# A change to a kernel

A Trainium2 kernel in Tile. Each change is traced through the code before it is run; then its result is given, and at the end why.

## The inputs

From the reference program:

~~~python
D_MODEL = 2048
BATCH = 1
SEQ = 256
DEPTH = 1
DIFF_HEADS = 8
DIFF_D = 64
NSA_HEADS = 8
NSA_KV = 2
NSA_GROUP = NSA_HEADS // NSA_KV
NSA_DK = 128
NSA_DV = 128
CMP_LEN = 32
CMP_STRIDE = 16
CMP_HIDDEN = 256
SLC_LEN = 64
SLC_TOPK = 16
WINDOW = 512
N_BUCKETS = 32
MAX_DISTANCE = 128
D_FF = 5632
CONV_W = 3
Q_BLOCK = 128
EPS = 1e-6
NEG = -1e30
FORCE = 1e30
TINY = 1e-30
DIFF_QK = DIFF_HEADS * 2 * DIFF_D
DIFF_V = DIFF_HEADS * 2 * DIFF_D
NSA_Q = NSA_HEADS * NSA_DK
NSA_K = NSA_KV * NSA_DK
NSA_V = NSA_KV * NSA_DV
N_GATES = NSA_HEADS * 3
SPLIT_SIZES = (DIFF_QK, DIFF_QK, DIFF_V, NSA_Q, NSA_K, NSA_V, NSA_K, NSA_V, NSA_K, NSA_V, N_GATES)
IN_COLS = 2 * DIFF_QK + DIFF_V + NSA_Q + 3 * (NSA_K + NSA_V) + N_GATES
MIX_WIDTH = DIFF_HEADS * 2 * DIFF_D + NSA_HEADS * NSA_DV
N_MIXERS = 2
N_A_LAYERS = (DEPTH + N_MIXERS - 1) // N_MIXERS
N_B_LAYERS = DEPTH // N_MIXERS
HGRN_EXPAND = 128
HGRN_HEADS = D_MODEL // HGRN_EXPAND
HGRN_KEY_DIM = HGRN_HEADS * HGRN_EXPAND
def setup_inputs(seed=0):
    out = dict(first_inputs(seed))
    for name, value in second_inputs(seed + 1).items():
        if name != "x":
            out[name + "_2"] = value
    return out
def setup_inputs(seed=0):
    import zlib
    import numpy as np
    out = dict(_drawn_inputs(seed))
    spreads = {}
    factors = {'lambda_q2': 51.384,
     'cmp_pos_k': 8.0,
     'conv_b': 5.499,
     'hgrn_gnorm_2': 16.437,
     'norm_pre_mix_2': 3.585,
     'norm_post_mix_2': 4.931,
     'norm_pre_ffn_2': 4.331,
     'norm_post_ffn_2': 23.139}
    for name, (base, spread) in spreads.items():
        noise = np.random.default_rng([zlib.crc32(name.encode()), seed]).standard_normal(out[name].shape)
        drawn = base * np.exp(spread * noise) if base else spread * noise
        out[name] = __import__('jax').numpy.asarray(drawn.astype(out[name].dtype))
    for name, factor in factors.items():
        out[name] = (out[name] * factor).astype(out[name].dtype)
    return out
~~~

## The kernel

This version passes the check below. Parts that the changes do not touch are left out, as marked.

~~~python
import math
from collections import deque
from contextlib import ExitStack
import numpy as np
import concourse.bass as bass
import concourse.tile as tile
from concourse import mybir
from concourse._compat import with_exitstack
F32 = mybir.dt.float32
F32R = mybir.dt.float32r
I32 = mybir.dt.int32
AF = mybir.ActivationFunctionType
ALU = mybir.AluOpType
AX = mybir.AxisListType
P = 128
T = 256
D = 2048
KB = D // P
DFF = 5632
FB = DFF // P
EPS = 1e-6
NEG = -1e30
# ... lines 23 to 29 stand in the diff
LOAD_AHEAD = 4
# ... lines 31 to 34 left out
    return bass.AP(tensor=a.tensor, offset=a.offset + off, ap=[list(a.ap[0])] + [list(d) for d in dims])
class Background:
    def __init__(self):
        self.tasks = deque()
        self.count = 0
    def add(self, gen):
        self.tasks.append(gen)
    def step(self):
        for _ in range(len(self.tasks)):
# ... lines 44 to 49 left out
    def tick(self):
        self.count += 1
        if self.count % TICK == 0:
            self.step()
    def flush(self):
        while self.tasks:
            self.step()
class Permits:
    def __init__(self, n):
        self.free = n
    def enter(self, n=1):
        while self.free < n:
            yield
        self.free -= n
    def leave(self, n=1):
        self.free += n
class Operand:
    def __init__(self, hi, lo, ready=False):
        self.hi, self.lo = hi, lo
        self.ready = set(range(FB)) if ready else set()
class Weights:
    def __init__(self, nc, units, ws, wh, wl):
        self.nc, self.units = nc, units
        self.ws, self.wh, self.wl = ws, wh, wl
        self.cur = self.loaded = self.done = 0
        self.raw, self.hi, self.lo = {}, {}, {}
    def load(self, i):
        ap, nkb, ncols, _ = self.units[i]
        t = self.ws.tile([P, UNIT], F32, name="ws")
# ... lines 79 to 83 left out
        _, nkb, ncols, split = self.units[i]
# ... lines 85 to 89 left out
        src = self.raw[i]
        self.nc.scalar.activation(h, src, AF.Copy)
        self.nc.vector.tensor_tensor(l, src, h, op=ALU.subtract)
        self.hi[i], self.lo[i] = h, l
# ... lines 94 to 103 left out
    def take(self):
        i = self.cur
        self.cur += 1
        self.ahead(i)
        raw = self.raw.pop(i)
        if self.units[i][3]:
            return self.hi.pop(i), self.lo.pop(i)
        return raw, None
@with_exitstack
def two_blocks(ctx: ExitStack, tc: tile.TileContext, a: dict, out: bass.AP, dbg=None):
    nc = tc.nc
    bg = Background()
    const = ctx.enter_context(tc.tile_pool(name="const", bufs=1))
    small = ctx.enter_context(tc.tile_pool(name="small", bufs=4))
    ws_p = ctx.enter_context(tc.tile_pool(name="ws", bufs=5))
# ... lines 119 to 152 stand in the diff
    def plan_f(arr, idx, nkb=KB, step=8):
        for k in range(0, nkb, step):
            n = min(step, nkb - k)
            units.append((arr[idx, :, k:k + n, :], n, P, True))
    def plan_wave(arr):
        for k in range(KB):
            units.append((arr[:, k, :], WAVE, P, True))
    def plan_cmp(arr):
# ... lines 161 to 173 stand in the diff
            HSEQ.append(("v", h // 4))
        HSEQ += [(h, 0), (h, 1), (h, 2)]
# ... lines 176 to 185 stand in the diff
    for i in range(8):
# ... lines 187 to 203 stand in the diff
    n = 0
    for h, j in HSEQ[WAVE:]:
        if h == "v":
            plan_v(a["hv"][j], 512)
        else:
            plan_f(a["hin"], n)
            n += 1
# ... lines 211 to 223 stand in the diff
            later(nc.gpsimd.dma_start, t, a[name], lag=lag)
        else:
            nc.gpsimd.dma_start(t, a[name])
        return t
    def later(fn, *args, lag=1):
        def gen():
            for _ in range(lag):
# ... lines 231 to 237 stand in the diff
    f2conv = load_const("f2conv", [P, 2 * FB, 3], lag=60)
    lbr = load_const("lbr", [P, 2, KB], lag=4)
    lb = const.tile([P, 2, KB], F32, name="lb")
    lb1 = const.tile([P, 2, KB], F32, name="lb1")
    def lower_bounds():
# ... lines 243 to 249 left out
        nc.vector.tensor_scalar(lb1, lb, -1.0, 1.0, op0=ALU.mult, op1=ALU.add)
    ones = const.tile([P, P], F32, name="ones")
# ... lines 252 to 258 stand in the diff
        nc.tensor.matmul(ps, l, rh, start=False, stop=last)
    def need(src, k):
# ... lines 261 to 276 stand in the diff
        for k in range(KB):
            if before:
                before(k)
            h, l = W.take()
            need(src, k)
            for b in range(WAVE):
                if k == 0 and b % 2 == 0:
                    pss += mm_ps((0, T), (T, 2 * T))
                ps = pss[b]
                sh, sl, last = src.hi[:, k, :], src.lo[:, k, :], k == KB - 1
                nc.tensor.matmul(ps, h[:, b, :], sh, start=k == 0 and b % 2 == 0, stop=False, skip_group_check=True)
                nc.tensor.matmul(ps, h[:, b, :], sl, start=False, stop=False, skip_group_check=True)
                nc.tensor.matmul(ps, l[:, b, :], sh, start=False, stop=last, skip_group_check=True)
# ... lines 290 to 312 stand in the diff
        nc.vector.tensor_scalar(ms, ps2, scale, EPS, op0=ALU.mult, op1=ALU.add)
        r = small.tile([P, 2], F32, name=name + "_r")
        nc.gpsimd.tensor_tensor(r, ms, half, op=ALU.pow)
        return r
    def diagonals(r):
        dg = small.tile([P, 2, P], F32, name="dg", bufs=2)
        nc.vector.tensor_scalar(dg[:, 0, :], ident, r[:, 0:1], None, op0=ALU.mult)
        nc.scalar.activation(dg[:, 1, :], ident, AF.Copy, scale=r[:, 1:2])
        return dg
    def spread(dg):
# ... lines 323 to 328 stand in the diff
        for t in range(2):
            nc.scalar.activation(on[:, t, :], po[:, t * P:(t + 1) * P], AF.Square, accum_out=ss[:, t:t + 1])
        yield
        rs = rsqrt_of(ss, 1.0 / P, "head")
# ... lines 333 to 340 stand in the diff
        yield
        return pt
# ... lines 343 to 442 stand in the diff
        mhl = Operand(ac.tile([P, KB, T], F32R, name="mh"), ac.tile([P, KB, T], F32R, name="ml"))
        V = ac.tile([P, 2, sum(VW)], F32, name="V")
        kT = ac.tile([P, 2, 2, T], F32, name="kT")
# ... lines 446 to 460 left out
        bias = ac.tile([P, 16, T], F32, name="bias", tag="bias")
# ... lines 462 to 465 left out
        cm = cp.enter_context(tc.tile_pool(name="cm", bufs=1))
# ... lines 467 to 474 left out
        def setup_small():
# ... lines 476 to 491 left out
            nc.vector.tensor_scalar(lam, lam, LAM_INIT, None, op0=ALU.add)
# ... lines 493 to 499 stand in the diff
        def evac_cmp(i, g, ps):
            evac(kcs[:, i, g, :], ps)
        def gather_blocks(i):
            yield
            yield
            for g in range(2):
                b = cm.tile([P, 32, NCMP], F32, name="blk")
                cols = slice(g * NCMP, (g + 1) * NCMP)
                nc.vector.tensor_tensor(b, view(kcs[:, i, g, :], 0, [[1, 32], [16, NCMP]]),
                                        pos[:, i, :, None].to_broadcast([P, 32, NCMP]), op=ALU.add)
                yield
                nc.scalar.activation(bh[i][:, :, cols], b, AF.Copy)
                yield
                nc.vector.tensor_tensor(bl[i][:, :, cols], b, bh[i][:, :, cols], op=ALU.subtract)
                yield
            gathered.add(i)
        gathered = set()
        for i in range(2):
            for g in range(2):
# ... lines 519 to 528 stand in the diff
            for t in range(2):
                nc.scalar.activation(V[:, t, o:o + VW[c]], pss[t], AF.Copy, scale=fr.r[:, t:t + 1])
# ... lines 531 to 535 left out
            have_v.add(c)
# ... lines 537 to 542 stand in the diff
            for l in range(32):
                if l % 4 == 0:
                    h, lo = W.take()
# ... lines 546 to 552 left out
        at = hp.enter_context(tc.tile_pool(name="at", bufs=2))
        q3 = hp.enter_context(tc.tile_pool(name="q3", bufs=3))
        state = set()
        def finish_cmp():
            yield
            hg = at.tile([2 * NCMP, 2, T], F32, name="hg", bufs=1)
            nc.scalar.activation(hg, hps[:2 * NCMP, :].rearrange("p (a b) -> p a b", a=2), AF.Gelu_apprx_tanh)
# ... lines 560 to 573 stand in the diff
            nc.vector.tensor_copy(kcc, ps[:, :n])
            yield
            for g in range(2):
                ps = bg_ps()
                for b in range(2):
# ... lines 579 to 584 stand in the diff
        VD = [24 + 256 + P * i for i in range(4)] + [24 + 256 + 512 + 256 + P * i for i in range(4)]
        def softmax_stats(n):
            return (small.tile([P, n], F32, name="mx"), small.tile([P, n], F32, name="ng"),
                    small.tile([P, n], F32, name="sm"), small.tile([P, n], F32, name="rc"))
# ... lines 589 to 594 left out
        def split_out(kb, src, gain=1.0):
# ... lines 596 to 601 left out
        def nsa_head(i, q):
            g = i // 4
            bh = bias[:, 8 + i, :]
# ... lines 605 to 610 stand in the diff
                nc.tensor.matmul(psB[:, s * P:(s + 1) * P], q[:, :P], kT[:, s, g, :P], start=True, stop=True)
# ... lines 612 to 620 left out
            for s in range(2):
# ... lines 622 to 627 stand in the diff
                nc.scalar.activation(c_[:, t, :], c_[:, t, :], AF.Exp, bias=ng[:, t:t + 1])
# ... lines 629 to 643 left out
            for s in range(2):
                for t, (lo, hi) in enumerate(((0, P), (P, 384))):
                    nc.vector.tensor_scalar(s_[:, s, lo:hi], s_[:, s, lo:hi], rg[:, 1 + s, t:t + 1], None,
# ... lines 647 to 652 stand in the diff
                    src = s_[:, s, (0, P, T)[j]:(0, P, T)[j] + P]
                    nc.tensor.transpose(ps[:, j * P:(j + 1) * P], src, ident)
                nc.tensor.transpose(ps[:, 384:], pc[:, s, :], ident)
                d = at.tile([P, 512], F32, name="pT", bufs=4)
                if s == 0:
                    nc.scalar.activation(d, ps, AF.Copy)
# ... lines 659 to 665 stand in the diff
                nc.tensor.matmul(po, V[:, 0, o:o + P], pT[s][:, :T], start=s == 0, stop=False)
                nc.tensor.matmul(po[:, P:], V[:, 1, o:o + P], pT[s][:, T:384], start=False, stop=False)
            for t in range(2):
                nc.tensor.matmul(po[:, t * P:(t + 1) * P], vcc[:, g, :], pT[t][:NCMP, 384:], start=False,
# ... lines 670 to 679 stand in the diff
                nc.tensor.matmul(pss[m][:, P:384], qk[r, 0, P:], qk[r, 1, :], start=True, stop=True)
                nc.tensor.matmul(pss[m][:, :P], qk[r, 0, :P], qk[r, 1, :P], start=True, stop=True)
            yield
            mx, ng, sm, rc = softmax_stats(4)
            s_ = at.tile([P, 2, 384], F32, name="s_", bufs=3)
            for m in range(2):
# ... lines 686 to 691 stand in the diff
                    j = 2 * m + t
                    nc.scalar.activation(s_[:, m, lo:hi], s_[:, m, lo:hi], AF.Exp, bias=ng[:, j:j + 1],
                                         accum_out=sm[:, j:j + 1])
# ... lines 695 to 697 left out
            for t, (lo, hi) in enumerate(((0, P), (P, 384))):
                nc.vector.tensor_scalar(s_[:, 1, lo:hi], s_[:, 1, lo:hi], rc[:, 2 + t:3 + t], None, op0=ALU.mult)
# ... lines 700 to 712 stand in the diff
            nc.tensor.matmul(po[:, P:T], aT[:, P:T], V[:, 0, v], start=True, stop=False)
            nc.tensor.matmul(po[:, P:T], aT[:, T:384], V[:, 1, v], start=False, stop=True)
# ... lines 715 to 720 stand in the diff
            evac(q, ps, P ** -0.5)
            bg.add(nsa_head(i, q))
# ... lines 723 to 726 left out
        for i in range(8):
            if i in (1, 4, 5):
                c = {1: 1, 4: 2, 5: 3}[i]
                later(evac_v, v_chunk(hhl, VW[c]), c)
            later(start_nsa, i, block(hhl))
# ... lines 732 to 742 stand in the diff
            z0 = 1 if centred else 2
            zs = [fc.tile([P, T + 2], F32, name=f"z{i}") for i in range(3)]
            for z in zs:
                nc.vector.memset(z[:, 0:z0], 0.0)
                if centred:
# ... lines 748 to 773 stand in the diff
                nc.scalar.activation(s, u, AF.Silu if centred else AF.Gelu_apprx_tanh)
                gated[i // 2] = s
# ... lines 776 to 782 stand in the diff
                nc.vector.tensor_mul(u, gated.pop(f), u)
                yield
                yield
                nc.scalar.activation(ahl.hi[:, f, :], u, AF.Copy)
                yield
# ... lines 788 to 812 stand in the diff
        gn = hc.tile([P, 1], F32, name="gn")
# ... lines 814 to 817 left out
        def gate_in(h, j, ps, lag=1):
# ... lines 819 to 838 left out
        def recur(h):
# ... lines 840 to 844 left out
            ks = ht.tile([P, T], F32, name="ks")
# ... lines 846 to 852 left out
            def keys(m):
# ... lines 854 to 867 stand in the diff
                    nc.tensor.matmul(ps[:, t * P:(t + 1) * P], kk[:, t * P:(t + 1) * P],
# ... lines 869 to 872 left out
# ... lines 873 to 878 stand in the diff
                tot = nt
                yield
# ... lines 881 to 894 stand in the diff
# ... lines 895 to 898 left out
            pt = yield from head_norm(po, ht)
            while 1 not in inputs[h]:
# ... lines 901 to 906 stand in the diff
            nc.vector.tensor_tensor(mhl.lo[:, h, :], u, mhl.hi[:, h, :], op=ALU.subtract)
            mhl.ready.add(h)
# ... lines 909 to 915 left out
        for n, (h, j) in enumerate(HSEQ):
# ... lines 917 to 932 stand in the diff
    nf = np.maximum(n, 1).astype(np.float32)
# ... lines 934 to 946 left out
def _layout(v):
    def blocks(w, nkb=KB):
        return w.reshape(nkb, P, -1, P).transpose(2, 1, 0, 3)
    def rows(w):
        return w.reshape(-1, P, w.shape[-1]).transpose(1, 0, 2)
# ... lines 952 to 963 stand in the diff
    o["win_va"] = cols[:, :, :VW[0]]
# ... lines 965 to 970 left out
# ... lines 971 to 988 stand in the diff
    seq += [(h, 3) for h in range(KB - 4, KB)]
    hin = np.concatenate([parts[j][:, h, :] for h, j in seq], 1)
# ... lines 991 to 1003 stand in the diff
    from concourse.bass_utils import run_bass_kernel_spmd
    arrays = _layout({k: np.asarray(v) for k, v in inputs.items()})
    arrays.update(_constants())
# ... lines 1007 to 1015 stand in the diff
~~~

## The check

Each version is built for the chip and then run in the instruction-level simulator with its race detector on. The run must end, and the outputs must be finite and agree with the reference within bounds. A version can fail by a data race, a semaphore race, a deadlock, NaN or inf, wrong values, a read of memory that it has not written, or a refusal by the build. The simulator fills memory that was never written with NaN and refuses most reads of bytes that still belong to an earlier tile. Tile gives a tile its slot at its first write; tiles of one tag take their slots in the order in which the code first writes them, while other ready work may be reordered; a deadlock over slots is found when the kernel is built. The race detector takes semaphore waits and drains, with what follows from them, as order. Queue order serves between TensorE's matmuls and transposes, except in the row-tile case below; on another engine it does not order a compute instruction's write after an earlier compute instruction's read, whatever the distance. It also counts as data races, when nothing orders them, two engines on one PSUM bank and 32-partition quadrant, reads included; two matmuls from different row tiles of one tiling mode into one bank and quadrant; and two Pool instructions in which different Q7 cores both read or both write the same 16 partitions, the cores being counted from each operand's start partition. A wait on an engine's compute instruction covers its earlier compute instructions. Most reads of SBUF or PSUM bytes last written under another tensor's name are refused, padding included.

## Change 1, to the kernel above

~~~diff
--- before.py
+++ after.py
@@ -23,7 +23,8 @@
 TINY = 1e-30
 LAM_INIT = 0.8 - 0.6 * math.exp(-0.3 * 0)
 NCMP = 15
-WAVE = 6
+WAVE = 8
+CH = 512
 UNIT = 1024
 VW = [408, 384, 384, 384]
 LEVELS = [1, 2, 4, 8, 16, 32, 64]
@@ -119,34 +120,37 @@
     wh_p = ctx.enter_context(tc.tile_pool(name="wh", bufs=3))
     wl_p = ctx.enter_context(tc.tile_pool(name="wl", bufs=3))
     act_p = ctx.enter_context(tc.tile_pool(name="acts", bufs=1))
-    ps_mm = ctx.enter_context(tc.tile_pool(name="ps_mm", bufs=3, space=bass.MemoryType.PSUM))
-    ps_bg = ctx.enter_context(tc.tile_pool(name="ps_bg", bufs=5, space=bass.MemoryType.PSUM))
+    ps_mm = ctx.enter_context(tc.tile_pool(name="ps_mm", bufs=4, space=bass.MemoryType.PSUM))
+    ps_bg = ctx.enter_context(tc.tile_pool(name="ps_bg", bufs=4, space=bass.MemoryType.PSUM))
     dram = ctx.enter_context(tc.tile_pool(name="dram", bufs=1, space=bass.MemoryType.DRAM))
     ctx.enter_context(tc.manual_schedule())
     mm_use = {}
-    mm_free = [3]
-    lent = [0]
+    mm_free = Permits(4)
+    banks = Permits(4)
+    lend = [0, False]
     def mm_ps(*cuts):
-        left = [len(cuts), mm_free]
-        if not mm_free[0] and lent[0]:
-            lent[0] -= 1
-            left[1] = None
-            t = bg_ps()
+        if not mm_free.free and lend[0] and banks.free:
+            t, owner = bg_ps(), banks
         else:
-            while not mm_free[0]:
+            while not mm_free.free:
                 assert bg.tasks
                 bg.step()
-            mm_free[0] -= 1
-            t = ps_mm.tile([P, 512], F32, name="mm")
+            t, owner = ps_mm.tile([P, 512], F32, name="mm"), mm_free
+        owner.free -= 1
+        if owner is banks:
+            lend[0] -= 1
         views = [t[:, a:b] for a, b in cuts]
+        left = [len(cuts), owner]
         for v in views:
             mm_use[id(v)] = (v, left)
         return views
     def evacuated(v):
         left = mm_use.pop(id(v))[1]
         left[0] -= 1
-        if left[1]:
-            left[1][0] += not left[0]
+        if not left[0]:
+            left[1].free += 1
+            if left[1] is banks and lend[1]:
+                lend[0] += 1
     def bg_ps():
         return ps_bg.tile([P, 512], F32, name="bg")
     units = []
@@ -161,13 +165,11 @@
         for l in range(0, 32, 4):
             units.append((arr[:, l:l + 4, :], 4, 2 * P, True))
     def plan_v(arr, width):
-        for k in range(0, KB, 2):
+        for k in range(0, arr.shape[1], 2):
             units.append((arr[:, k:k + 2, :], 2, width, True))
-    def plan_d(arr, idx):
-        k = 0
-        for n in (8, 8, 7, 7, 7, 7):
-            units.append((arr[idx, :, k:k + n, :], n, P, True))
-            k += n
+    def plan_t(arr):
+        for k in range(KB):
+            units.append((arr[:, k, :], 2, CH, True))
     HSEQ = []
     for h in range(KB):
         if h % 4 == 0:
@@ -176,10 +178,8 @@
         if h < KB - 4:
             HSEQ.append((h, 3))
     HSEQ += [(h, 3) for h in range(KB - 4, KB)]
-    HSEQ = HSEQ[1:8] + HSEQ[:1] + HSEQ[8:]
+    HSEQ = HSEQ[1:9] + HSEQ[:1] + HSEQ[9:]
     plan_wave(a["win_w"])
-    for i in range(2):
-        plan_f(a["win_f"], i)
     plan_v(a["win_va"], VW[0])
     plan_cmp(a["cw1k"])
     plan_cmp(a["cw1v"])
@@ -187,17 +187,17 @@
         if i in (1, 4, 5):
             plan_v(a["win_vb"][{1: 0, 4: 1, 5: 2}[i]], 384)
         for j in range(3):
-            plan_f(a["win_f"], 2 + 3 * i + j)
+            plan_f(a["win_f"], 3 * i + j)
     def plan_out(w, rest):
-        plan_wave(w)
-        for i in range(KB - WAVE):
-            plan_f(rest, i)
+        plan_t(w)
+        for c in range(2):
+            plan_v(rest[c], CH)
     def plan_ffn(w, up, down):
         plan_wave(w)
         for i in range(2 * FB - WAVE):
             plan_f(up, i)
-        for i in range(KB):
-            plan_d(down, i)
+        for c in range(4):
+            plan_v(down[c], CH)
     plan_out(a["wout_w"], a["wout"])
     plan_ffn(a["wup_w"], a["wup"], a["wdown"])
     plan_wave(a["hin_w"])
@@ -211,13 +211,14 @@
     plan_out(a["hout_w"], a["hout"])
     plan_ffn(a["f2in_w"], a["f2in"], a["f2out"])
     W = Weights(nc, units, ws_p, wh_p, wl_p)
-    x = act_p.tile([P, KB, T], F32, name="x")
-    def slot(s, name, dtype=F32R):
-        return act_p.tile([P, KB, T], dtype, name=name, tag=s)
+    x = act_p.tile([P, 2, D], F32, name="x")
+    def slot(s, name, shape=(P, KB, T), dtype=F32R):
+        return act_p.tile(list(shape), dtype, name=name, tag=s)
     W.load(0)
     W.loaded = 1
-    for k, n in ((0, 1), (1, 1), (2, 2), (4, 4), (8, 4), (12, 4)):
-        nc.scalar.dma_start(x[:, k:k + n, :], a["xT"][:, k:k + n, :])
+    xv = a["x"].rearrange("(t p) d -> p t d", t=2)
+    for o, n in ((0, 128), (128, 384), (512, 512), (1024, 1024)):
+        nc.scalar.dma_start(x[:, :, o:o + n], xv[:, :, o:o + n])
     def load_const(name, shape, dtype=F32, lag=0):
         t = const.tile(shape, dtype, name="c_" + name)
         if lag:
@@ -231,7 +232,7 @@
                 yield
             fn(*args)
         bg.add(gen())
-    gains = load_const("gains", [P, 8, KB])
+    gains = load_const("gains", [P, 4, KB])
     ident = load_const("ident", [P, P])
     convw = load_const("convw", [P, 2 * FB, 3], lag=60)
     convb = load_const("convb", [P, 2 * FB], lag=60)
@@ -252,7 +253,7 @@
     nc.vector.memset(ones, 1.0)
     half = const.tile([P, 2], F32, name="half")
     nc.vector.memset(half, -0.5)
-    G_PRE1, G_POST1, G_PREF1, G_POSTF1, G_PRE2, G_POST2, G_PREF2, G_POSTF2 = range(8)
+    G_PRE1, G_PREF1, G_PRE2, G_PREF2 = range(4)
     def mm3(ps, h, l, rh, rl, first, last):
         nc.tensor.matmul(ps, h, rh, start=first, stop=False)
         nc.tensor.matmul(ps, h, rl, start=False, stop=False)
@@ -261,16 +262,14 @@
         while k not in src.ready:
             assert bg.tasks
             bg.step()
-    def block(src, nkb=KB):
+    def block(src):
         ps, = mm_ps((0, T))
-        k = 0
-        for n in ([8, 8] if nkb == KB else [8, 8, 7, 7, 7, 7]):
-            h, l = W.take()
-            for j in range(n):
-                need(src, k)
-                mm3(ps, h[:, j, :], l[:, j, :], src.hi[:, k, :], src.lo[:, k, :], k == 0, k == nkb - 1)
-                k += 1
-                bg.tick()
+        for k in range(KB):
+            if k % 8 == 0:
+                h, l = W.take()
+            need(src, k)
+            mm3(ps, h[:, k % 8, :], l[:, k % 8, :], src.hi[:, k, :], src.lo[:, k, :], k == 0, k == KB - 1)
+            bg.tick()
         return ps
     def wave(src, before=None, after=None):
         pss = []
@@ -290,23 +289,33 @@
                 bg.tick()
                 if b == 2 and after:
                     after(k)
-        lent[0] = 2
+        lend[0] = 2
         return pss
-    def v_chunk(src, width):
+    def mm3_t(ps, src, k, t, h, l, first, last):
+        xh, xl = src.hi[:, k, t * P:(t + 1) * P], src.lo[:, k, t * P:(t + 1) * P]
+        nc.tensor.matmul(ps, xh, h, start=first, stop=False)
+        nc.tensor.matmul(ps, xh, l, start=False, stop=False)
+        nc.tensor.matmul(ps, xl, h, start=False, stop=last)
+        for _ in range(2):
+            bg.tick()
+    def v_chunk(src, width, nkb=KB):
         pss = [mm_ps((0, width))[0] for _ in range(2)]
-        for u in range(KB // 2):
+        for k in range(nkb):
+            if k % 2 == 0:
+                h, l = W.take()
+            need(src, k)
+            for t, ps in enumerate(pss):
+                mm3_t(ps, src, k, t, h[:, k % 2, :], l[:, k % 2, :], k == 0, k == nkb - 1)
+        return pss
+    def wave_t(src):
+        pss = [[mm_ps((0, CH))[0] for _ in range(2)] for _ in range(2)]
+        for k in range(KB):
             h, l = W.take()
-            for j in range(2):
-                k = 2 * u + j
-                for t, ps in enumerate(pss):
-                    xh = src.hi[:, k, t * P:(t + 1) * P]
-                    xl = src.lo[:, k, t * P:(t + 1) * P]
-                    nc.tensor.matmul(ps, xh, h[:, j, :], start=k == 0, stop=False)
-                    nc.tensor.matmul(ps, xh, l[:, j, :], start=False, stop=False)
-                    nc.tensor.matmul(ps, xl, h[:, j, :], start=False, stop=k == KB - 1)
-                bg.tick()
-                bg.tick()
-                bg.tick()
+            need(src, k)
+            for c in range(2):
+                for t in range(2):
+                    mm3_t(pss[c][t], src, k, t, h[:, c, :], l[:, c, :], k == 0, k == KB - 1)
+        lend[0] = 2
         return pss
     def rsqrt_of(ps2, scale, name):
         ms = small.tile([P, 2], F32, name=name + "_ms")
@@ -323,6 +332,10 @@
         ps = bg_ps()[:, :T]
         nc.tensor.matmul(ps, ones, dg.rearrange("p a b -> p (a b)"), start=True, stop=True)
         return ps
+    def total(ss, name):
+        s2 = small.tile([P, 2], F32, name=name)
+        nc.vector.tensor_reduce(s2, ss, axis=AX.X, op=ALU.add)
+        return s2
     def head_norm(po, pool):
         ss = small.tile([P, 2], F32, name="hss")
         on = pool.tile([P, 2, P], F32, name="on")
@@ -333,8 +346,10 @@
         yield
         for t in range(2):
             nc.scalar.activation(on[:, t, :], po[:, t * P:(t + 1) * P], AF.Copy, scale=rs[:, t:t + 1])
+        banks.leave()
         yield
         yield
+        yield from banks.enter()
         pt = bg_ps()[:, :T]
         for t in range(2):
             nc.tensor.transpose(pt[:, t * P:(t + 1) * P], on[:, t, :], ident)
@@ -343,100 +358,89 @@
     class Front:
         def __init__(self, g, h):
             self.g, self.h = g, h
-            self.ps = bg_ps()
-            self.sq = {}
+            self.ss = small.tile([P, 2, 4], F32, name="fss")
             self.R = self.r = None
         def make(self, k):
+            ps = bg_ps()[:, :T]
+            for t in range(2):
+                nc.tensor.transpose(ps[:, t * P:(t + 1) * P], x[:, t, k * P:(k + 1) * P], ident)
             gk = gains[:, self.g, k:k + 1]
-            nc.scalar.activation(self.h.hi[:, k, :], x[:, k, :], AF.Copy, scale=gk)
-            nc.vector.scalar_tensor_tensor(self.h.lo[:, k, :], x[:, k, :], gk, self.h.hi[:, k, :],
+            nc.scalar.activation(self.h.hi[:, k, :], ps, AF.Copy, scale=gk)
+            nc.vector.scalar_tensor_tensor(self.h.lo[:, k, :], ps, gk, self.h.hi[:, k, :],
                                            op0=ALU.mult, op1=ALU.subtract)
-            self.sq[k] = small.tile([P, T], F32, name="sq", bufs=3)
-            nc.scalar.activation(self.sq[k], x[:, k, :], AF.Square)
             self.h.ready.add(k)
-        def stat(self, k):
-            sq = self.sq.pop(k)
-            for t in range(2):
-                nc.tensor.matmul(self.ps[:, t:t + 1], sq[:, t * P:(t + 1) * P], ones[:, 0:1],
-                                 start=k == 0 and t == 0, stop=k == KB - 1, skip_group_check=True)
+        def squares(self, c):
+            for t in range(2):
+                sq = small.tile([P, CH], F32, name="sq", bufs=2)
+                nc.scalar.activation(sq, x[:, t, c * CH:(c + 1) * CH], AF.Square, accum_out=self.ss[:, t, c:c + 1])
         def factor(self):
-            self.r = rsqrt_of(self.ps[:, 0:2], 1.0 / D, "front")
+            self.r = rsqrt_of(total(self.ss, "fs"), 1.0 / D, "front")
             self.dg = diagonals(self.r)
         def finish(self):
             self.R = fr_p.tile([P, T], F32, name="R")
             nc.scalar.activation(self.R, spread(self.dg), AF.Copy)
     fr_p = ctx.enter_context(tc.tile_pool(name="fr", bufs=2))
     class Back:
-        def __init__(self, g, yg):
-            self.g, self.yg = g, yg
-            self.acc = fr_p.tile([P, T], F32, name="acc", bufs=1)
-        def evac(self, m, ps):
-            gm = gains[:, self.g, m:m + 1]
-            if m == 0:
-                nc.scalar.activation(self.acc, ps, AF.Square)
-                nc.scalar.activation(self.yg[:, m, :], ps, AF.Copy, scale=gm)
-                evacuated(ps)
-                return
-            sq = small.tile([P, T], F32, name="sq", bufs=3)
-            nc.scalar.activation(sq, ps, AF.Square)
-            nc.scalar.activation(self.yg[:, m, :], ps, AF.Copy, scale=gm)
+        def __init__(self, name, yg):
+            self.yg = yg
+            self.gb = slot("B", "gb", (P, D), F32)
+            g = a[name]
+            nc.gpsimd.dma_start(self.gb, bass.AP(tensor=g.tensor, offset=g.offset, ap=[[0, P], [1, D]]))
+            self.ss = small.tile([P, 2, 4], F32, name="bss")
+        def square(self, c, t, ps):
+            sq = small.tile([P, CH], F32, name="sq", bufs=2)
+            nc.scalar.activation(sq, ps, AF.Square, accum_out=self.ss[:, t, c:c + 1])
+        def gain(self, c, t, ps):
+            cols = slice(c * CH, (c + 1) * CH)
+            nc.vector.tensor_mul(self.yg[:, t, cols], ps, self.gb[:, cols])
             evacuated(ps)
-            if m < KB - 1:
-                nc.vector.tensor_add(self.acc, self.acc, sq)
-            else:
-                self.last = sq
-            if m == KB - 2:
-                later(self.partial, lag=2)
-        def sums(self, s, first):
-            for t in range(2):
-                nc.tensor.matmul(self.ps[:, t:t + 1], s[:, t * P:(t + 1) * P], ones[:, 0:1],
-                                 start=first and t == 0, stop=not first, skip_group_check=True)
-        def partial(self):
-            self.ps = bg_ps()
-            self.sums(self.acc, True)
-        def factor(self):
-            self.sums(self.last, False)
-            return spread(diagonals(rsqrt_of(self.ps[:, 0:2], 1.0 / D, "back")))
-        def residual(self, R, k, n):
-            y = self.yg[:, k:k + n, :]
-            nc.vector.tensor_tensor(y, y, R[:, None, :].to_broadcast([P, n, T]), op=ALU.mult)
-            nc.vector.tensor_add(x[:, k:k + n, :], x[:, k:k + n, :], y)
-    GROUPS = {0: 1, 1: 1, 2: 2, 4: 2, 6: 2, 8: 2, 10: 2, 12: 2, 14: 2}
-    def boundary(back, g, h):
-        R = back.factor() if back else None
+        def evac(self, c, pss):
+            for t, ps in enumerate(pss):
+                self.square(c, t, ps)
+                self.gain(c, t, ps)
+        def factor(self, pss):
+            for t, ps in enumerate(pss):
+                self.square(3, t, ps)
+            self.r = rsqrt_of(total(self.ss, "bs"), 1.0 / D, "back")
+        def residual(self, o, n):
+            for t in range(2):
+                xs = x[:, t, o:o + n]
+                nc.vector.scalar_tensor_tensor(xs, self.yg[:, t, o:o + n], self.r[:, t:t + 1], xs,
+                                               op0=ALU.mult, op1=ALU.add)
+    def boundary(back, pss, g, h):
         fr = Front(g, h)
-        made = [0]
-        def upto(k):
-            while made[0] <= min(k, KB - 1):
-                m = made[0]
-                if m in GROUPS and back:
-                    back.residual(R, m, GROUPS[m])
-                fr.make(m)
-                made[0] += 1
+        if back:
+            back.factor(pss)
+            back.residual(0, P)
+            for t in range(2):
+                back.gain(3, t, pss[t])
+        for k in range(2):
+            if back and k:
+                back.residual(k * P, P)
+            fr.make(k)
+        def before(k):
+            if back and k % 2 == 0 and k < KB - 2:
+                back.residual((k + 2) * P, 2 * P)
         def after(k):
-            if k == 0:
-                fr.stat(0)
-            if k < KB - 1:
-                fr.stat(k + 1)
+            if k < KB - 2:
+                fr.make(k + 2)
+            c = {2: 0, 6: 1, 10: 2, 13: 3}.get(k)
+            if c is not None:
+                fr.squares(c)
             if k == KB - 2:
                 fr.factor()
             if k == KB - 1:
                 fr.finish()
-        pss = wave(h, lambda k: upto(k + 2), after)
-        return fr, pss
-    def out_blocks(src, g, pool, tag):
-        pss = wave(src)
-        back = Back(g, pool.tile([P, KB, T], F32, name="yg", tag=tag))
-        for m, ps in enumerate(pss):
-            later(back.evac, m, ps)
-        for m in range(WAVE, KB):
-            ps = block(src)
-            if m < KB - 1:
-                later(back.evac, m, ps)
-            else:
-                bg.flush()
-                back.evac(m, ps)
-        return back
+        return fr, wave(h, before, after)
+    def out_chunks(src, name, pool, tag):
+        pss = wave_t(src)
+        back = Back(name, pool.tile([P, 2, D], F32, name="yg", tag=tag))
+        for c in range(2):
+            later(back.evac, c, pss[c])
+        later(back.evac, 2, v_chunk(src, CH))
+        pss = v_chunk(src, CH)
+        bg.flush()
+        return back, pss
     with ExitStack() as ph:
         ac = ph.enter_context(tc.tile_pool(name="ac", bufs=1))
         hhl = Operand(slot("A", "hh"), slot("B", "hl"))
@@ -493,7 +497,7 @@
             nc.vector.tensor_scalar(g08, subln, 1.0 - LAM_INIT, None, op0=ALU.mult)
             lower_bounds()
         later(setup_small, lag=24)
-        fr, pss = boundary(None, G_PRE1, hhl)
+        fr, pss = boundary(None, None, G_PRE1, hhl)
         def evac(dst, ps, scale=1.0):
             nc.vector.scalar_tensor_tensor(dst, ps, scale, fr.R, op0=ALU.mult, op1=ALU.mult)
             evacuated(ps)
@@ -519,10 +523,11 @@
                 later(evac_cmp, i, g, pss[2 * i + g])
         for g in range(2):
             later(evac, kT[:, 0, g, :], pss[4 + g])
-        bg.add(gather_blocks(0))
-        for g in range(2):
-            later(evac, kT[:, 1, g, :], block(hhl))
-        bg.add(gather_blocks(1))
+            later(evac, kT[:, 1, g, :], pss[6 + g])
+        def gather_all():
+            for i in range(2):
+                yield from gather_blocks(i)
+        bg.add(gather_all())
         have_v = set()
         def evac_v(pss, c):
             o = sum(VW[:c])
@@ -537,6 +542,7 @@
         later(evac_v, v_chunk(hhl, VW[0]), 0)
         while len(gathered) < 2:
             bg.step()
+        lend[0] = 0
         hps, = mm_ps((0, 512))
         for i in range(2):
             o = hps[:2 * NCMP, i * T:(i + 1) * T]
@@ -560,14 +566,17 @@
             evacuated(hps)
             yield
             yield
+            yield from banks.enter()
             ps = bg_ps()
             n = 2 * NCMP
             for i in range(4):
                 nc.tensor.transpose(ps[:, i * n:(i + 1) * n], hg[:, i // 2, (i % 2) * P:(i % 2 + 1) * P], ident[:n, :n])
             hT = at.tile([P, 2, 2, n], F32, name="hT", bufs=1)
             nc.scalar.activation(hT, ps[:, :4 * n].rearrange("p (a b c) -> p a b c", a=2, b=2), AF.Copy)
-            yield
-            yield
+            banks.leave()
+            yield
+            yield
+            yield from banks.enter()
             ps = bg_ps()
             for b in range(2):
                 nc.tensor.matmul(ps[:, :n], cw2[:, 0, b, :], hT[:, 0, b, :], start=b == 0, stop=b == 1)
@@ -579,6 +588,7 @@
                     nc.tensor.matmul(ps[:NCMP, :P], hT[:, 1, b, g * NCMP:(g + 1) * NCMP],
                                      cw2[:, 1, b, :], start=b == 0, stop=b == 1)
                 nc.vector.tensor_copy(vcc[:, g, :], ps[:NCMP, :P])
+            banks.leave()
             state.add("cmp")
         bg.add(finish_cmp())
         VS = {0: 24, 1: 24 + 256 + 512}
@@ -605,6 +615,7 @@
             while "cmp" not in state:
                 yield
             yield from heads.enter()
+            yield from banks.enter(2)
             psA, psB = bg_ps(), bg_ps()
             for s in range(2):
                 nc.tensor.matmul(psA[:, s * T:(s + 1) * T], q[:, P:], kT[:, s, g, :], start=True, stop=True)
@@ -622,6 +633,7 @@
                 score_max(s_[:, s, :P], psB[:, s * P:(s + 1) * P], bh[:, P:], mx[:, 2 + 2 * s:3 + 2 * s])
                 score_max(s_[:, s, P:], psA[:, s * T:(s + 1) * T], bh, mx[:, 3 + 2 * s:4 + 2 * s])
             nc.vector.tensor_scalar(ng, mx, -1.0, None, op0=ALU.mult)
+            banks.leave(2)
             yield
             pc = pcs[i % 2]
             for t in range(2):
@@ -647,6 +659,7 @@
                                             op0=ALU.mult)
             yield
             pT = []
+            yield from banks.enter(2)
             for s in range(2):
                 ps = bg_ps()
                 for j in range(3):
@@ -659,7 +672,9 @@
                 else:
                     nc.vector.tensor_copy(d, ps)
                 pT.append(d)
-            yield
+            banks.leave(2)
+            yield
+            yield from banks.enter()
             po = bg_ps()[:, :T]
             for s in range(2):
                 o = VS[g] + s * P
@@ -670,10 +685,12 @@
                                  stop=t == 1)
             yield
             yield from split_out(2 * i, po)
+            banks.leave()
             heads.leave()
         def diff_head(i, qk):
             bh = bias[:, i, :]
             yield from heads.enter()
+            yield from banks.enter(2)
             pss = [bg_ps() for _ in range(2)]
             for m in range(2):
                 r = slice(64 * m, 64 * m + 64)
@@ -686,6 +703,7 @@
                 score_max(s_[:, m, :P], pss[m][:, :P], bh[:, P:], mx[:, 2 * m:2 * m + 1])
                 score_max(s_[:, m, P:], pss[m][:, P:384], bh, mx[:, 2 * m + 1:2 * m + 2])
             nc.vector.tensor_scalar(ng, mx, -1.0, None, op0=ALU.mult)
+            banks.leave(2)
             yield
             for m in range(2):
                 for t, (lo, hi) in enumerate(((0, P), (P, 384))):
@@ -700,13 +718,16 @@
                 nc.vector.scalar_tensor_tensor(s_[:, 0, lo:hi], s_[:, 0, lo:hi], rc[:, t:t + 1], s_[:, 1, lo:hi],
                                                op0=ALU.mult, op1=ALU.add)
             yield
+            yield from banks.enter()
             ps = bg_ps()
             for j in range(3):
                 o = (0, P, T)[j]
                 nc.tensor.transpose(ps[:, j * P:(j + 1) * P], s_[:, 0, o:o + P], ident)
             aT = at.tile([P, 512], F32, name="pT", bufs=4)
             nc.scalar.activation(aT[:, :384], ps[:, :384], AF.Copy)
-            yield
+            banks.leave()
+            yield
+            yield from banks.enter()
             po = bg_ps()
             v = slice(VD[i], VD[i] + P)
             nc.tensor.matmul(po[:, :P], aT[:, :P], V[:, 0, v], start=True, stop=True)
@@ -715,6 +736,7 @@
             yield
             pt = yield from head_norm(po, at)
             yield from split_out(2 * i + 1, pt, g08)
+            banks.leave()
             heads.leave()
         def start_nsa(i, ps):
             q = q3.tile([P, T], F32, name="nq")
@@ -732,11 +754,11 @@
             qk = q3.tile([P, 2, T], F32, name="dqk")
             later(start_diff, i, block(hhl), qk, 0)
             later(start_diff, i, block(hhl), qk, 1)
-        back = out_blocks(mhl, G_POST1, ac, "bias")
+        back, pss = out_chunks(mhl, "g_post1", ac, "bias")
         hp.close()
         hhl = Operand(slot("A", "hh"), slot("B", "hl"))
-        fr, pss = boundary(back, G_PREF1, hhl)
-    def ffn(hhl, fr, pss, cw, cb, centred, gp):
+        fr, pss = boundary(back, pss, G_PREF1, hhl)
+    def ffn(hhl, fr, pss, cw, cb, centred, post):
         with ExitStack() as ph:
             fc = ph.enter_context(tc.tile_pool(name="fc", bufs=1))
             ft = ph.enter_context(tc.tile_pool(name="ft", bufs=4))
@@ -748,26 +770,29 @@
                     nc.vector.memset(z[:, T + 1:], 0.0)
             ahl = Operand(fc.tile([P, FB, T], F32R, name="ah"), fc.tile([P, FB, T], F32R, name="al"))
             gated = {}
+            lend[:] = 3, True
             def conv(i, ps):
-                z = zs[i % 3]
+                while not zs:
+                    yield
+                z = zs.pop()
                 nc.vector.tensor_tensor(z[:, z0:z0 + T], ps, fr.R, op=ALU.mult)
                 evacuated(ps)
+                yield
                 u = ft.tile([P, T], F32, name="u")
-                taps = [(0, 0), (1, 1), (2, 2)]
-                j, o = taps[2]
                 if cb is not None:
-                    nc.vector.tensor_scalar(u, z[:, o:o + T], cw[:, i, j:j + 1], cb[:, i:i + 1],
-                                            op0=ALU.mult, op1=ALU.add)
+                    nc.scalar.activation(u, z[:, 2:2 + T], AF.Identity, scale=cw[:, i, 2:3], bias=cb[:, i:i + 1])
                 else:
-                    nc.vector.tensor_scalar(u, z[:, o:o + T], cw[:, i, j:j + 1], None, op0=ALU.mult)
-                for j, o in taps[:2]:
-                    nc.vector.scalar_tensor_tensor(u, z[:, o:o + T], cw[:, i, j:j + 1], u,
+                    nc.scalar.activation(u, z[:, 2:2 + T], AF.Copy, scale=cw[:, i, 2:3])
+                yield
+                for j in range(2):
+                    nc.vector.scalar_tensor_tensor(u, z[:, j:j + T], cw[:, i, j:j + 1], u,
                                                    op0=ALU.mult, op1=ALU.add)
+                zs.append(z)
                 return u
             def gate_task(i, ps, lag=1):
                 for _ in range(lag):
                     yield
-                u = conv(i, ps)
+                u = yield from conv(i, ps)
                 yield
                 yield
                 s = ft.tile([P, T], F32, name="s", bufs=2)
@@ -776,7 +801,7 @@
             def up_task(i, ps, lag=1):
                 for _ in range(lag):
                     yield
-                u = conv(i, ps)
+                u = yield from conv(i, ps)
                 f = i // 2
                 while f not in gated:
                     yield
@@ -788,25 +813,23 @@
                 nc.vector.tensor_tensor(ahl.lo[:, f, :], u, ahl.hi[:, f, :], op=ALU.subtract)
                 ahl.ready.add(f)
             for i in range(WAVE):
-                bg.add((up_task if i % 2 else gate_task)(i, pss[i], 1 + i))
+                bg.add((up_task if i % 2 else gate_task)(i, pss[i], 1 + 6 * (i // 2) + i % 2))
             for i in range(WAVE, 2 * FB):
                 bg.add((up_task if i % 2 else gate_task)(i, block(hhl)))
-            back = Back(gp, slot("A", "yg", F32))
-            for m in range(KB):
-                ps = block(ahl, FB)
-                if m < KB - 1:
-                    later(back.evac, m, ps)
-                else:
-                    bg.flush()
-                    back.evac(m, ps)
-        return back
-    back = ffn(hhl, fr, pss, convw, convb, False, G_POSTF1)
+            back = Back(post, slot("A", "yg", (P, 2, D), F32))
+            for c in range(3):
+                later(back.evac, c, v_chunk(ahl, CH, FB))
+            pss = v_chunk(ahl, CH, FB)
+            bg.flush()
+            lend[:] = 0, False
+        return back, pss
+    back, pss = ffn(hhl, fr, pss, convw, convb, False, "g_postf1")
     with ExitStack() as ph:
         hc = ph.enter_context(tc.tile_pool(name="hc", bufs=1))
         hp = ExitStack()
         ht = hp.enter_context(tc.tile_pool(name="ht", bufs=3))
         hhl = Operand(slot("B", "hh"), hc.tile([P, KB, T], F32R, name="hl2", tag="hl2"))
-        fr, pss = boundary(back, G_PRE2, hhl)
+        fr, pss = boundary(back, pss, G_PRE2, hhl)
         mhl = Operand(slot("A", "mh"), hc.tile([P, KB, T], F32R, name="ml2"))
         masks = hc.tile([P, len(LEVELS), P], I32, name="masks")
         nc.gpsimd.dma_start(masks, a["masks"])
@@ -854,14 +877,17 @@
                 nc.scalar.activation(kk.rearrange("p (b s i) -> p b s i", s=2, i=m),
                                      view(lv, 0, [[2 * m, T // (2 * m)], [3 * T + m, 2], [1, m]]), AF.Copy)
             keys(1)
+            yield from banks.enter()
             ps = bg_ps()
             for t in range(2):
                 nc.tensor.matmul(ps[:, t * P:(t + 1) * P], ks[:, t * P:(t + 1) * P], q[:, t * P:(t + 1) * P],
                                  start=True, stop=True)
             yield
             nc.scalar.activation(Md, ps[:, :T].rearrange("p (t s) -> p t s", t=2), AF.Copy)
+            banks.leave()
             yield
             for n, m in enumerate(LEVELS):
+                yield from banks.enter()
                 ps = bg_ps()
                 nb = P // (2 * m)
                 for t in range(2):
@@ -873,6 +899,7 @@
                 yield
                 nc.vector.copy_predicated(Md, masks[:, n:n + 1, :].to_broadcast([P, 2, P]),
                                           ps[:, :T].rearrange("p (t s) -> p t s", t=2))
+                banks.leave()
                 up_v = view(lv, 0, [[2 * T + m, 2], [2 * m, 2 * nb2], [1, m]])
                 tv_f = tot.rearrange("p a b -> p (a b)")
                 nc.vector.tensor_tensor(up_v, up_v, view(tv_f, 1, [[-1, 2], [2, 2 * nb2], [0, m]]), op=ALU.mult)
@@ -881,14 +908,17 @@
                 if m < P // 2:
                     keys(2 * m)
                     yield
+            yield from banks.enter()
             ps = bg_ps()
             nc.tensor.matmul(ps[:, :P], lv[:, 0, :P], lv[:, 2, P:], start=True, stop=True)
             nc.tensor.matmul(ps[:, P:T], lv[:, 3, P:], lv[:, 1, :P], start=True, stop=True)
             yield
             nc.scalar.activation(view(M, P, [[1, T]]), ps[:, :T], AF.Copy)
+            banks.leave()
             while h // 4 not in have_v:
                 yield
             yield
+            yield from banks.enter()
             po = bg_ps()
             vt, vo = have_v[h // 4], (h % 4) * P
             for t in range(2):
@@ -901,6 +931,7 @@
                 yield
             u = ht.tile([P, T], F32, name="ou")
             nc.vector.scalar_tensor_tensor(u, pt, gn, sig[:, 1, :], op0=ALU.mult, op1=ALU.mult)
+            banks.leave()
             yield
             nc.scalar.activation(mhl.hi[:, h, :], u, AF.Copy)
             yield
@@ -917,16 +948,21 @@
             if h == "v":
                 later(evac_hv, v_chunk(hhl, 512), j)
             else:
-                bg.add(gate_in(h, j, pss[n] if n < WAVE else block(hhl), 1 + n // 2 if n < WAVE else 1))
-        back = out_blocks(mhl, G_POST2, hc, "hl2")
+                bg.add(gate_in(h, j, pss[n] if n < WAVE else block(hhl), 1 + n if n < WAVE else 1))
+        lend[0] = 0
+        back, pss = out_chunks(mhl, "g_post2", hc, "hl2")
         hp.close()
         hhl = Operand(slot("A", "hh"), slot("B", "hl"))
-        fr, pss = boundary(back, G_PREF2, hhl)
-    back = ffn(hhl, fr, pss, f2conv, None, True, G_POSTF2)
-    R = back.factor()
-    for k in range(0, KB, 4):
-        back.residual(R, k, 4)
-        nc.sync.dma_start(out[:, k:k + 4, :], x[:, k:k + 4, :])
+        fr, pss = boundary(back, pss, G_PREF2, hhl)
+    back, pss = ffn(hhl, fr, pss, f2conv, None, True, "g_postf2")
+    back.factor(pss)
+    for o in range(0, D, CH):
+        if o == CH:
+            for t in range(2):
+                back.gain(3, t, pss[t])
+        back.residual(o, CH)
+        for t in range(2):
+            (nc.sync if t else nc.scalar).dma_start(out[t * P:(t + 1) * P, o:o + CH], x[:, t, o:o + CH])
 def _constants():
     delta = 255 - np.arange(384)
     n = np.maximum(delta, 0)
@@ -952,12 +988,12 @@
     def feats(g):
         return g.reshape(-1, P).T
     o = {}
-    o["xT"] = rows(v["x"][0].T)
+    o["x"] = v["x"][0]
     w = v["w_in"][0]
     dq, dk, dv, nq, kc, vc, ks, vs, kw, vw, g = np.split(
         w, np.cumsum([1024, 1024, 1024, 1024, 256, 256, 256, 256, 256, 256]), axis=1)
-    fb = [kw] + [m[:, P * i:P * i + P] for i in range(8) for m in (nq, dq, dk)]
-    o["win_w"] = rows(np.concatenate([kc, vc, ks], 1))
+    fb = [m[:, P * i:P * i + P] for i in range(8) for m in (nq, dq, dk)]
+    o["win_w"] = rows(np.concatenate([kc, vc, ks, kw], 1))
     o["win_f"] = blocks(np.concatenate(fb, 1))
     cols = np.concatenate([g, vs[:, :P], vw[:, :P], dv[:, :512], vs[:, P:], vw[:, P:], dv[:, 512:]], 1)
     cols = rows(cols)
@@ -971,18 +1007,23 @@
     o["lq"] = np.stack([v["lambda_q1"][0], v["lambda_q2"][0], v["lambda_k1"][0], v["lambda_k2"][0]], 1)
     o["relb"] = v["rel_bias"]
     o["gains"] = np.stack([feats(v[n][0]) for n in (
-        "pre_mix_norm", "post_mix_norm", "pre_ffn_norm", "post_ffn_norm",
-        "norm_pre_mix_2", "norm_post_mix_2", "norm_pre_ffn_2", "norm_post_ffn_2")], 1)
+        "pre_mix_norm", "pre_ffn_norm", "norm_pre_mix_2", "norm_pre_ffn_2")], 1)
+    for n, name in (("g_post1", "post_mix_norm"), ("g_postf1", "post_ffn_norm"),
+                    ("g_post2", "norm_post_mix_2"), ("g_postf2", "norm_post_ffn_2")):
+        o[n] = v[name][0]
+    def chunks(w):
+        r = rows(w)
+        return r.reshape(P, r.shape[1], -1, CH).transpose(2, 0, 1, 3)
     wo = v["w_out"][0].reshape(2, 8, P, D)[::-1].transpose(1, 0, 2, 3).reshape(D, D)
     nw = WAVE * P
-    o["wout_w"], o["wout"] = rows(wo[:, :nw]), blocks(wo[:, nw:])
+    o["wout_w"], o["wout"] = rows(wo[:, :2 * CH]), chunks(wo[:, 2 * CH:])
     def paired(w):
         return np.stack([w[..., :DFF].reshape(-1, FB, P), w[..., DFF:].reshape(-1, FB, P)], 2)
     up = paired(v["w_up"][0]).reshape(D, 2 * DFF)
     o["wup_w"], o["wup"] = rows(up[:, :nw]), blocks(up[:, nw:])
     o["convw"] = paired(v["conv_w"][0]).reshape(3, 2 * FB, P).transpose(2, 1, 0)
     o["convb"] = paired(v["conv_b"]).reshape(2 * FB, P).T
-    o["wdown"] = blocks(v["w_down"][0], FB)
+    o["wdown"] = chunks(v["w_down"][0])
     w = v["hgrn_w_in_2"][0]
     parts = [w[:, D * j:D * j + D].reshape(D, KB, P) for j in (0, 1, 2, 4)]
     seq = [(h, j) for h in range(KB) for j in range(4) if h < KB - 4 or j < 3]
@@ -991,13 +1032,13 @@
     o["hin_w"], o["hin"] = rows(hin[:, :nw]), blocks(hin[:, nw:])
     o["hv"] = rows(w[:, 3 * D:4 * D]).reshape(P, KB, 4, 512).transpose(2, 0, 1, 3)
     wo = v["hgrn_w_out_2"][0]
-    o["hout_w"], o["hout"] = rows(wo[:, :nw]), blocks(wo[:, nw:])
+    o["hout_w"], o["hout"] = rows(wo[:, :2 * CH]), chunks(wo[:, 2 * CH:])
     o["lbr"] = v["hgrn_lower_bounds_2"].reshape(2, KB, P).transpose(2, 0, 1)
     o["gnorm"] = v["hgrn_gnorm_2"][0][:, None]
     up = paired(v["ffn_w_in_2"][0]).reshape(D, 2 * DFF)
     o["f2in_w"], o["f2in"] = rows(up[:, :nw]), blocks(up[:, nw:])
     o["f2conv"] = paired(v["ffn_w_conv_2"][0]).reshape(3, 2 * FB, P).transpose(2, 1, 0)
-    o["f2out"] = blocks(v["ffn_w_out_2"][0], FB)
+    o["f2out"] = chunks(v["ffn_w_out_2"][0])
     return {k: np.ascontiguousarray(x) for k, x in o.items()}
 def kernel(**inputs):
     import concourse.bacc as bacc
@@ -1007,9 +1048,8 @@
     nc = bacc.Bacc("TRN2", target_bir_lowering=False, num_devices=1)
     aps = {k: nc.dram_tensor(f"in_{k}", v.shape, mybir.dt.from_np(v.dtype), kind="ExternalInput").ap()
            for k, v in arrays.items()}
-    out = nc.dram_tensor("out_0", (P, KB, T), F32, kind="ExternalOutput").ap()
+    out = nc.dram_tensor("out_0", (T, D), F32, kind="ExternalOutput").ap()
     with tile.TileContext(nc) as tc:
         two_blocks(tc, aps, out)
     r = run_bass_kernel_spmd(nc, [{f"in_{k}": v for k, v in arrays.items()}], core_ids=[0])
-    got = r.results[0]["out_0"]
-    return np.ascontiguousarray(got.transpose(2, 1, 0).reshape(1, T, D))
+    return r.results[0]["out_0"].reshape(1, T, D)
~~~

### Trace

1. The hunks, in order.
- `WAVE = 8`, `CH = 512`.
- PSUM pools go from 3 + 5 to 4 + 4 banks. `Permits` objects `mm_free` and `banks` replace the lists; `lend` replaces `lent`.
- `plan_v` takes its length from `arr.shape[1]`; `plan_d` goes and `plan_t` is new; in `HSEQ` the first entry moves behind the next eight; the first two `win_f` blocks move into the wave.
- `x` becomes token-major `[P, 2, D]`, loaded by four DMAs; `gains` shrinks to four rows.
- `block` and `v_chunk` are reworked; `mm3_t`, `wave_t` and `total` are new.
- `Front.make` transposes `x` through a `bg` bank. `Back` gets `gb` in slot "B", `ss` and chunk evacuation. `boundary` and `out_chunks` are rewritten.
- The head and recurrence tasks gain `banks.enter/leave`.
- `conv` becomes a generator over a list of three z tiles.
- Layouts, final loop and output shape change.

2. Weight units against takes. `plan_wave` gives 8·128 = 1024 columns, `plan_t` 2·512 = 1024, `plan_v` 2·512 = 1024: each fits `UNIT`. In mixer one the wave takes 16 units, then `v_chunk(hhl, VW[0])`, the two cmp plans and the heads with `plan_f(a["win_f"], 3 * i + j)`; `fb` no longer starts with `kw`, so index 0 is nq of head 0. The wave concatenates kc, vc, ks, kw, two blocks each, so `pss[6 + g]` is kw and feeds `kT[:, 1, g, :]`. Output: `plan_t` 16 units, then two 8-unit chunks, as `out_chunks` takes them. Down: 44 rows by twos is 22 units, four times. The sequences agree.

3. `HSEQ`. It begins ("v",0), (0,0)…(0,3), (1,0)…(1,3). `HSEQ[1:9]` is exactly eight non-"v" entries, then the "v". The wave therefore holds no value chunk, and `hin` columns split at `nw` = 1024 in the same order.

4. Does any column of `x` get read before its residual? Before the wave, columns 0–127 and 128–255 are finished for makes 0 and 1. `before(0)` finishes 256–511, and `after(0)`, `after(1)` make 2 and 3. `before(2)` finishes 512–767 for makes 4 and 5. `before(12)` finishes 1792–2047 for makes 14 and 15, the last at `after(13)`. Squares: chunk 0 at k=2 (done at k=0), chunk 1 at 6 (done at 4), chunk 2 at 10 (done at 8), chunk 3 at 13 (done at 12). `factor` at 14 thus sees all eight `ss` cells written, and `need` finds k made at each trip.

5. Slot "B": can `gb` and the next operand wait on each other? `Back` is built after the last matmul that reads the old `hl` or `hh` there, so the gain DMA only waits on earlier work. The next writer is `fr.make(0)`. The last `gb` read is `back.gain(3, t, pss[t])`, placed before the `fr.make` loop. The cycle is absent. After the first FFN `yg` sits in "A" and `hh` in "B"; `mh` in "A" is first written after the residuals. With `hl2`, `yg` has the same 16 KiB. In the final loop the gains for chunk 3 come at `o == CH`, ahead of its residual at 1536.

6. PSUM accounting. The wave takes four two-view `mm` banks. At a boundary `bg.flush()` has run, and the two remaining accumulators are released by `gain(3)` before `wave`, so `mm_free` is 4 and the assertion in `mm_ps` is not reached. `wave_t` takes four; the next `v_chunk` finds `mm_free` 0 and `lend` 2, and borrows two `bg` banks; the last takes `mm` banks that the evacuations of chunks 0 and 1 have released. `lend[0] = 0` precedes `hps` and the recurrent output wave. In the FFN up to three banks are lent and returned through `lend[1]`; should the last pair be borrowed, `left[1].free += 1` still restores `banks`.

7. Permit deadlock? `enter(2)` takes both at once. A diff head enters for `po`, `head_norm` leaves and re-enters, the caller leaves: balanced. The recurrence holds `pt` during `while 1 not in inputs[h]`, but the main stream never waits on `banks`; it waits only on `mm_free` and falls back only when a bank is free. `Front.make` and `spread` take `bg` tiles without permits, yet run after a flush and release them on their own evacuation. `finish_cmp` uses bg tiles one after another under one permit, each copied at once.

8. `wave` starts only `b % 2 == 0` in a shared bank, so no start of the second half clears the bits under the first half's partial sums, as the Trainium skill describes for `first_mm` over a bank and quadrant. Each `v_chunk` accumulator owns its bank, so both t groups may start. The two transposes of `make` fill disjoint halves and accumulate nothing.

9. Engine rules. `make` reads PSUM on ScalarE, then with one PSUM input on VectorE; `gain` likewise has one PSUM input and `gb` in SBUF. The skill's limit of one PSUM tensor input for VectorE is kept. `pow` on GpSimd reads SBUF `ms`. `AF.Identity` takes a `[P, 1]` scale and bias, both permitted by ACTIVATE. Same-bank reads by the two engines are ordered by dependency tracking.

10. `conv`. A z is popped before its write and appended after its last tap, so three tasks cannot overlap on one. Halos: z0 = 2 uses 0–1 as zeros and reads 2–257; centred writes 1–256 and keeps 0 and 257 zero. A gate's `u` lives about three steps, an up's about five, against four slots; `s` has two. Wave lags 1, 2, 7, 8, 13, 14, 19, 20 space pairs by six steps, while blocks add one task per 16 ticks. A wave `s` is consumed within about a step, and a block `s` within about one block, so two suffice. `TICK` is left out, so the peak of live `u` cannot be counted exactly; the spacing makes four look enough.

11. Space. `sq` goes from 3 KiB to 4 KiB, `acc` drops 1 KiB, `gains` shrinks, small statistics add some 512 bytes: near neutral. The total cannot be formed.

12. Values. `chunks` yields (c, P, k, 512), matching `down[c]` and `rest[c]`; `out` is (T, D) and the loop writes every row and column.

13. No step gives a certain failure. The riskiest access is `gb` in slot "B" before the next `hl` or `hh`, closed by the gains placed ahead of `fr.make`. The residual doubt is a slot deadlock over `u` or `bg`. A pass is forecast.

Verdict before the run: it passes the check (chance of passing: 75 in 100).

### Result

The version passed the check.

## Why change 1 passed

A near version deadlocked:

~~~text
DeadlockException: Deadlock detected!
Tile blk_824 (needed by I-825, InstTensorTensor from kernel.py::511) is waiting for a slot of tag 'blk' (without tag= or offset=, a tile's tag is its name) of pool 'cm' (bufs=1); all of that tag's slots are held by blk_822.
Tile ws_898 (needed by I-899, InstDMACopy from kernel.py::82) is waiting for a slot of tag 'ws' (without tag= or offset=, a tile's tag is its name) of pool 'ws' (bufs=5); all of that tag's slots are held by ws_784, ws_810, ws_834, ws_858, ws_880.
If the tiles on a line above must be live at the same time, raise bufs= for their tag or give some of them another tag.
  line 1049, in kernel: with tile.TileContext(nc) as tc:
~~~

From that version to this one:

~~~diff
--- before.py
+++ after.py
@@ -412,9 +412,10 @@
         if back:
             back.factor(pss)
-            for k in range(2):
+            back.residual(0, P)
+            for t in range(2):
+                back.gain(3, t, pss[t])
+        for k in range(2):
+            if back and k:
                 back.residual(k * P, P)
-        for k in range(2):
-            if back:
-                back.gain(3, k, pss[k])
             fr.make(k)
         def before(k):
@@ -524,6 +525,8 @@
             later(evac, kT[:, 0, g, :], pss[4 + g])
             later(evac, kT[:, 1, g, :], pss[6 + g])
-        for i in range(2):
-            bg.add(gather_blocks(i))
+        def gather_all():
+            for i in range(2):
+                yield from gather_blocks(i)
+        bg.add(gather_all())
         have_v = set()
         def evac_v(pss, c):
~~~

`blk` is one slot: pool `cm` has `bufs=1`, and `gather_blocks` writes a new `b` per trip, then reads it by `nc.scalar.activation(bh[i][:, :, cols], b, AF.Copy)` and, after one more yield, by a VectorE subtract.

In the near version `bg.add(gather_blocks(i))` ran for both i, so both generators stepped together. After their two opening yields, generator 1's add, a write of `blk_824`, came in code order directly after generator 0's write of `blk_822`. The subtract that frees `blk_822` stands later on VectorE, behind the add waiting for the slot. That is the message's pair: I-825, an `InstTensorTensor`, waits for tag `blk`, held by `blk_822`. The `ws_898` line is likely a consequence, with all five slots still awaiting consumers. The kernel before change 1 put two `block(hhl)` calls between the two adds. With kw in the wave that spacing is gone; `yield from gather_blocks(i)` restores it by running the second after the first.

The other hunk likely removes a second cycle, not named by the message: `fr.make(0)` would write `hl` or `hh` in slot "B" before `back.gain(3, 1, pss[1])` reads `gb` there. Not run alone.

The rule, from the code and the message: under `tc.manual_schedule()`, a single-slot tile's last reader must precede the next tile's first write on that engine.

On a chip. No chip run of this version is shown, and a pass in the simulator leaves that open.

The trace in hindsight. The forecast was right, but the trace never examined `blk`, `gather_blocks` or `gather_all`; step 1 omits that hunk. Step 5 closes the other differing hunk correctly: the `gb` gains precede `fr.make`.

Step 7 is false twice. "it waits only on `mm_free`": `need` also waits on `src.ready`, and `while len(gathered) < 2` waits on the gather tasks. "yet run after a flush": the first boundary has `back` None and no flush is printed before it. Step 6's "At a boundary `bg.flush()` has run" overlooks that boundary too.

Step 10's lifetimes of `u` in steps follow from the printed yields; what it leaves open is the peak of live `u`, since `TICK` is not printed, and the pass settles that four `u` slots do not deadlock in this build. It also settles the `bg` slot doubt and, for the unformed sum of step 11, that the space fits.

To carry over. When a change brings two generator tasks closer together, check each `bufs=1` tile that both write: run their yields in step and see whether the second write precedes the first tile's last reader on the same engine.
